# A change to a kernel

A Trainium2 kernel in raw Bass. Each change is traced through the code before it is run; then its result is given, and at the end why.

## The inputs

From the reference program:

~~~python
D_MODEL = 1024
BATCH = 1
SEQ = 1024
DEPTH = 1
DEC_BATCH = 8
DEC_SEQ = 4
PAST_LEN = 2048
PAGE_SIZE = 128
A_HEADS = 4
A_DK = 128
A_DV = 128
A_WIDTH = A_HEADS * A_DK
A_CHUNK = 64
ATT_GROUPS = ((128, 1), (512, 4), (2048, 16))
N_GROUPS = 3
G_HEADS = 4
HEAD_DIM = 128
ATT_WIDTH = N_GROUPS * G_HEADS * HEAD_DIM
ATT_BLOCK = 128
ROT_DIM = HEAD_DIM // 4
ROPE_THETA = 500000.0
SPLITS = (A_WIDTH, 2 * A_WIDTH, 3 * A_WIDTH, 4 * A_WIDTH,
          4 * A_WIDTH + ATT_WIDTH, 4 * A_WIDTH + 2 * ATT_WIDTH, 4 * A_WIDTH + 3 * ATT_WIDTH)
IN_COLS = 4 * A_WIDTH + 3 * ATT_WIDTH + 2 * D_MODEL
P_HEADS = 8
N_KEYS = 128
N_EXPERTS = N_KEYS * N_KEYS
P_QDIM = 256
P_HALF = P_QDIM // 2
P_TOPK = 16
P_BLOCK = 256
EPS = 1e-6
kernel_name = "hgrn2_dilated_window_peer_adaln_step"
_drawn_inputs = setup_inputs
def setup_inputs(seed: int = 0) -> dict:
    key = jax.random.key(seed)
    ks = iter(jax.random.split(key, 32))
    nrm = lambda shape, scale: jax.random.normal(next(ks), shape, jnp.float32) * scale
    gain = lambda shape: 1.0 + nrm(shape, 0.02)
    D = D_MODEL
    return {
        "x_prompt": nrm((BATCH, SEQ, D), 1.0),
        "x_sample": nrm((DEC_BATCH, DEC_SEQ, D), 1.0),
        "cache_kv_g1": nrm((DEPTH, DEC_BATCH, 2, G_HEADS, min(ATT_GROUPS[0][0], PAST_LEN), HEAD_DIM), 1.0),
        "cache_kv_g2": nrm((DEPTH, DEC_BATCH, 2, G_HEADS, min(ATT_GROUPS[1][0], PAST_LEN), HEAD_DIM), 1.0),
        "cache_kv_g3": nrm((DEPTH, DEC_BATCH, 2, G_HEADS, min(ATT_GROUPS[2][0], PAST_LEN), HEAD_DIM), 1.0),
        "state_hgrn": nrm((DEPTH, DEC_BATCH, A_HEADS, A_DK, A_DV), 1.0),
        "c_prompt": nrm((BATCH, D), 1.0),
        "c_sample": nrm((DEC_BATCH, D), 1.0),
        "w_ada": nrm((DEPTH, D, 6 * D), 0.5 * D ** -0.5),
        "b_ada": nrm((DEPTH, 6 * D), 0.02),
        "norm1_w": gain((DEPTH, D)),
        "norm2_w": gain((DEPTH, D)),
        "w_in": nrm((DEPTH, D, IN_COLS), D ** -0.5),
        "lb_logits": nrm((DEPTH + 1, A_WIDTH), 0.5),
        "hgrn_norm_w": gain((DEPTH, A_DV)),
        "q_norm_w": gain((DEPTH, HEAD_DIM)),
        "k_norm_w": gain((DEPTH, HEAD_DIM)),
        "w_branch_a": nrm((DEPTH, A_WIDTH, D), A_WIDTH ** -0.5),
        "w_branch_b": nrm((DEPTH, G_HEADS * HEAD_DIM, D), (G_HEADS * HEAD_DIM) ** -0.5),
        "w_out": nrm((DEPTH, D, D), D ** -0.5),
        "peer_wq": nrm((DEPTH, D, P_HEADS * P_QDIM), D ** -0.5),
        "peer_qn_w": gain((DEPTH, P_QDIM)),
        "peer_k1": nrm((DEPTH, P_HEADS, N_KEYS, P_HALF), P_HALF ** -0.5),
        "peer_k2": nrm((DEPTH, P_HEADS, N_KEYS, P_HALF), P_HALF ** -0.5),
        "peer_u": nrm((DEPTH, N_EXPERTS, D), D ** -0.5),
        "peer_v": nrm((DEPTH, N_EXPERTS, D), P_HEADS ** -0.5),
    }
def setup_inputs(seed=0):
    import zlib
    import numpy as np
    out = dict(_drawn_inputs(seed))
    spreads = {}
    factors = {'cache_kv_g1': 5.8,
     'cache_kv_g2': 5.959,
     'cache_kv_g3': 6.173,
     'norm1_w': 3.011,
     'norm2_w': 20.1,
     'hgrn_norm_w': 8.0,
     'q_norm_w': 8.0,
     'k_norm_w': 4.031,
     'peer_qn_w': 22.854}
    for name, (base, spread) in spreads.items():
        noise = np.random.default_rng([zlib.crc32(name.encode()), seed]).standard_normal(out[name].shape)
        drawn = base * np.exp(spread * noise) if base else spread * noise
        out[name] = __import__('jax').numpy.asarray(drawn.astype(out[name].dtype))
    for name, factor in factors.items():
        out[name] = (out[name] * factor).astype(out[name].dtype)
    return out
~~~

## The kernel

This version passes the check below. Parts that the changes do not touch are left out, as marked.

~~~python
import numpy as np
import concourse.bass as bass
from concourse import mybir
from contextlib import ExitStack
from dataclasses import dataclass
F32 = mybir.dt.float32
F32R = mybir.dt.float32r
U32 = mybir.dt.uint32
I32 = mybir.dt.int32
ALU = mybir.AluOpType
ACT = mybir.ActivationFunctionType
AX_X = mybir.AxisListType.X
P = 128
D = 1024
DC = D // P
SEQ = 1024
DEC_B, DEC_T, PAST = 8, 4, 2048
S_TOK = DEC_B * DEC_T
TOK = SEQ + S_TOK
HEADS, DH = 4, 128
WIDTH = HEADS * DH
GROUPS = ((128, 1), (512, 4), (2048, 16))
G = len(GROUPS)
# ... lines 24 to 26 left out
CHUNK = 32
N_CH = P // CHUNK
# ... lines 29 to 34 left out
BLOCK = 512
# ... lines 36 to 59 left out
        self.eng, self.sem, self.n = eng, sem, 0
    def link(self, ins):
        self.n += 1
        ins.then_inc(self.sem, 1)
        self.eng.wait_ge(self.sem, self.n)
def at_least(eng, sem, value):
    if value > 0:
        eng.wait_ge(sem, value)
# ... lines 68 to 88 left out
QUARTER = 32
class InWeights:
    HALF = DC // 2
# ... lines 92 to 96 left out
        sem = lambda name: nc.alloc_semaphore(name=name)
        self.raw_in = [sem("in_w0_loaded"), sem("in_w1_loaded")]
        self.split_own, self.split_done = sem("split_own"), sem("split_done")
        self.order = Order(nc.gpsimd, self.split_own)
# ... lines 101 to 116 left out
class Modulation:
    TURNS = MOD_BLOCKS + 2
    def __init__(self, nc, keep, bank, const, x, dram, first_room):
        self.nc, self.const, self.dram = nc, const, dram
        sem = lambda name: nc.alloc_semaphore(name="mod_" + name)
# ... lines 122 to 125 left out
        self.bias = keep("ada_bias", [MOD_ROWS, MOD_SLOTS, BLOCK])
# ... lines 127 to 131 left out
        self.bias_loaded = [sem(f"bias{k}_loaded") for k in range(MOD_SLOTS)]
# ... lines 133 to 147 left out
    def load_bias(self, b):
        sp = self.nc.sync
        at_least(sp, self.row_ready, b - MOD_SLOTS + 1)
        sp.dma_start(self.bias[:, b % MOD_SLOTS], self.b_dram[0:1, b * BLOCK:(b + 1) * BLOCK].broadcast_to([MOD_ROWS, BLOCK])).then_inc(self.bias_loaded[b % MOD_SLOTS], 16)
# ... lines 152 to 158 left out
    def product(self, b):
# ... lines 160 to 162 left out
        for c in range(DC):
            rows = slice(c % 4 * QUARTER, (c % 4 + 1) * QUARTER)
            ins = pe.matmul(self.acc[rows, b % 2, :], self.c_t[:, c, :], self.room(b)[:, c, :], start=(c < 4), stop=(c >= 4))
# ... lines 166 to 176 left out
    def rows(self, b):
        dve = self.nc.vector
        dve.wait_ge(self.sum_done, b + 1)
        dve.wait_ge(self.bias_loaded[b % MOD_SLOTS], 16 * (b // MOD_SLOTS + 1))
        at_least(dve, self.stored[b % 2], 16 * (b // 2))
        dve.tensor_tensor(self.out[:, b % 2, :], self.sum[:, b % 2, :], self.bias[:, b % MOD_SLOTS, :], ALU.add).then_inc(self.row_ready, 1)
# ... lines 183 to 201 left out
    def dve(self, t):
        if t - 1 >= MOD_FIRST and t - 1 < MOD_BLOCKS:
            self.rows(t - 1)
def opening_phase(nc, ph, span, const, x, modulation, in_weights, n_hi, n_lo, x_rows):
    sb, psum, sem = ph.sb, ph.psum, ph.sem
    R = MOD_ROWS
    tiles = span.full
    N = len(tiles)
    HALF = DC // 2
    rows, x_t, c_rows = sb("norm_rows", [P, N, D]), sb("x_turned", [P, DC, BLOCK]), sb("c_rows", [R, D])
    squares = n_lo[:, 0:D // BLOCK].rearrange("p c k -> p (c k)")
# ... lines 213 to 218 left out
    turned = psum("n_turned", [P, 2, HALF, P])
    c_loaded, silu_done, c_turned, c_copied, own = sem("c_loaded"), sem("silu_done"), sem("c_turned"), sem("c_copied"), sem("mod_own")
# ... lines 221 to 226 left out
    def _(sp):
# ... lines 228 to 230 left out
        for n, w, at in tiles[0:2]:
            sp.dma_start(rows[:, n, :], x_rows(at, w)).then_inc(rows_in[n], 16)
        modulation.load(1)
        for n, w, at in tiles[2:]:
            sp.dma_start(rows[:, n, :], x_rows(at, w)).then_inc(rows_in[n], 16)
# ... lines 236 to 257 left out
    def _(act):
        link = Order(act, act_own).link
        act.wait_ge(c_loaded, 32)
        nc.scalar.activation(c_rows[:], c_rows[:], ACT.Silu).then_inc(silu_done, 1)
        def measure(n):
            act.wait_ge(rows_in[n], 16)
            link(nc.scalar.activation(squares, rows[:, n, :], ACT.Square, accum_out=stat[:, n, 0:1]))
            nc.scalar.activation(stat[:, n, 1:2], stat[:, n, 0:1], ACT.Sqrt, bias=const["eps"][:], scale=1.0 / D).then_inc(root_done, 1)
# ... lines 266 to 270 left out
        for c in range(DC):
            act.wait_ge(gains_ready, c // HALF + 1)
            act.wait_ge(turned_copied, 2 * N)
            nc.scalar.activation(x_t[:, c, :], x_t[:, c, :], ACT.Identity, bias=cols[:, 0, c:c + 1], scale=cols[:, 1, c:c + 1]).then_inc(moved, 1)
    @block.tensor
    def _(pe):
        pe.wait_ge(silu_done, 1)
# ... lines 278 to 281 left out
        def turn(n):
            pe.wait_ge(rows_scaled, n + 1)
            for half in range(2):
                u = 2 * n + half
                at_least(pe, turned_copied, u - 1)
                for c in range(HALF):
                    at = (half * HALF + c) * P
                    ins = nc.tensor.transpose(turned[:, half, c, :], rows[:, n, at:at + P], const["ident"][:])
# ... lines 290 to 305 left out
    def _(dve):
        link = Order(dve, own).link
# ... lines 308 to 314 left out
        def scale(n):
            dve.wait_ge(root_done, n + 1)
            link(nc.vector.reciprocal(stat[:, n, 1:2], stat[:, n, 1:2]))
            nc.vector.tensor_scalar(rows[:, n, :], rows[:, n, :], stat[:, n, 1:2], None, ALU.mult).then_inc(rows_scaled, 1)
        def copy(n):
            for half in range(2):
                dve.wait_ge(turned_done, 2 * n + half + 1)
                nc.vector.tensor_copy(x_t[:, half * HALF:(half + 1) * HALF, n * P:(n + 1) * P], turned[:, half]).then_inc(turned_copied, 1)
# ... lines 323 to 333 left out
        for n in range(N):
# ... lines 335 to 337 left out
            if n < 2:
                modulation.rows(n)
        gains(0)
        modulation.rows(2)
# ... lines 342 to 346 left out
        modulation.rows(3)
# ... lines 348 to 391 left out
        sem = lambda name: nc.alloc_semaphore(name=name + tag)
# ... lines 393 to 404 left out
def norm_phase(nc, ph, span, beside, const, gains, n_hi, n_lo, src_rows, held, keep_rows, peer_weights=None):
    sb, psum, sem = ph.sb, ph.psum, ph.sem
    tiles = span.tiles
    N = len(tiles)
    rows = held if held is not None else sb("norm_rows", [P, 2, D])
    of_rows = lambda n, w: rows[0:w, n if held is not None else n % 2, :]
    normed = sb("normed", [P, 2, D])
# ... lines 412 to 415 left out
    squares = sb("norm_squares", [P, D])
    turned = psum("n_turned", [P, 2, DC, P])
# ... lines 418 to 423 left out
    def _(sp):
        def load(n):
            if held is None and n < N:
                _, w, at = tiles[n]
                at_least(sp, normed_done, n - 1)
                sp.dma_start(rows[0:w, n % 2, :], src_rows(at, w)).then_inc(rows_loaded[n % 2], 16)
# ... lines 430 to 437 left out
        for n, w, at in tiles:
            load(n + 2)
            if keep_rows is not None:
                sp.wait_ge(normed_done, n + 1)
                sp.dma_start(keep_rows(at, w), normed[0:w, n % 2, :]).then_inc(kept[n % 2], 16)
# ... lines 443 to 451 left out
    def _(act):
        order = Order(act, act_own)
        def measure(n):
# ... lines 455 to 458 left out
            order.link(nc.scalar.activation(squares[0:w, :], of_rows(n, w), ACT.Square, accum_out=stat[0:w, n % 2, 0:1]))
            nc.scalar.activation(stat[0:w, n % 2, 1:2], stat[0:w, n % 2, 0:1], ACT.Sqrt, bias=const["eps"][0:w, :],
                                 scale=1.0 / D).then_inc(root_done, 1)
        measure(0)
        for n, w, at in tiles:
            if n + 1 < N:
                measure(n + 1)
            if not span.split:
                act.wait_ge(turned_done, n + 1)
                nc.scalar.copy(n_hi[:, :, n * P:n * P + w], turned[:, n % 2, :, 0:w]).then_inc(copied, 1)
            beside.act(9.0)
    @block.vector
    def _(dve):
        order = Order(dve, own)
        link = order.link
        dve.wait_ge(gains.loaded, 16 * gains.loads)
        link(nc.vector.tensor_scalar(scale_p[:], scale_p[:], 1.0, None, ALU.add))
        ins = nc.vector.tensor_tensor(scale_p[:], scale_p[:], weight[:], ALU.mult)
# ... lines 477 to 482 left out
        def normalize(n):
# ... lines 484 to 489 left out
            link(nc.vector.reciprocal(stat[0:w, s, 1:2], stat[0:w, s, 1:2]))
# ... lines 491 to 493 left out
            link(nc.vector.scalar_tensor_tensor(out=normed[0:w, s, :], in0=of_rows(n, w), scalar=stat[0:w, s, 1:2],
                                                in1=gain[0:w, :], op0=ALU.mult, op1=ALU.mult))
            nc.vector.tensor_tensor(normed[0:w, s, :], normed[0:w, s, :], shift[0:w, :], ALU.add).then_inc(normed_done, 1)
        normalize(0)
        for n, w, at in tiles:
            if n + 1 < N:
                normalize(n + 1)
            if span.split:
                dve.wait_ge(turned_done, n + 1)
                part = (slice(None), slice(None), slice(n * P, n * P + w))
                link(nc.vector.tensor_copy(n_hi[part], turned[:, n % 2, :, 0:w]))
                nc.vector.tensor_tensor(n_lo[part], turned[:, n % 2, :, 0:w], n_hi[part].bitcast(F32), ALU.subtract).then_inc(copied, 1)
            beside.dve(9.0)
    @block.tensor
    def _(pe):
        for n, w, at in tiles:
            pe.wait_ge(normed_done, n + 1)
            at_least(pe, copied, n - 1)
            for c in range(DC):
                ins = nc.tensor.transpose(turned[:, n % 2, c, 0:w], normed[0:w, n % 2, c * P:(c + 1) * P], const["ident"][0:w, 0:w])
# ... lines 514 to 531 left out
class GateBlocks:
# ... lines 533 to 537 left out
    SLOTS = 3
    SPLITS = {0: (2, 0, 0), 7: (2, 1, 7), 8: (3, 0, 8), 9: (3, 1, 8)}
    def __init__(self, nc, keep, bank, span, weights, n_hi, n_lo, x, dram):
        self.nc, self.span, self.n_hi, self.n_lo, self.dram = nc, span, n_hi, n_lo, dram
        self.raw, self.w_hi, self.w_lo = weights.raw, weights.hi, weights.lo
        sem = lambda name: nc.alloc_semaphore(name="gates_" + name)
# ... lines 544 to 548 left out
        self.order = Order(nc.gpsimd, self.split_own)
        self.w_dram = x["w_in"]
        self.before = len(column_blocks(BLOCK)) - self.BLOCKS
# ... lines 552 to 568 left out
    def pool(self, t):
# ... lines 570 to 578 left out
        self.order.link(pool.tensor_copy(self.w_hi[b][:, part], self.raw[:, half]))
# ... lines 580 to 600 left out
def project_phase(nc, ph, span, beside, const, n_hi, n_lo, split_weights, ahead, x, consts, dram):
    sb, psum, sem = ph.sb, ph.psum, ph.sem
    WB = span.w_cols
    NH = WB // DH
    SLOTS = 3
    tiles = span.tiles
# ... lines 607 to 614 left out
    square = sb("qk_square", [P, NH, DH])
    sums, roots = sb("qk_sums", [P, SLOTS, NH]), sb("qk_roots", [P, SLOTS, NH])
# ... lines 617 to 695 left out
    def _(act):
        order = Order(act, act_own)
        for n, (_, kind, _) in enumerate(blocks):
            for u, s, r, (_, _, k, cost) in numbered(n):
# ... lines 700 to 703 left out
                if kind == "QK":
                    for h in range(heads):
                        ins = nc.scalar.activation(square[:, h, :], acc[:, s, h * DH:(h + 1) * DH], ACT.Square,
                                                   accum_out=sums[:, s, h:h + 1])
                    order.link(ins)
                    nc.scalar.activation(roots[:, s, 0:heads], sums[:, s, 0:heads], ACT.Sqrt, bias=const["eps"][:],
# ... lines 710 to 717 left out
    def _(dve):
        order = Order(dve, own)
        link = order.link
        done = 0
        dve.wait_ge(consts_in, 16 * (2 + sum(P // w for _, w, _ in tiles)))
        for n, (_, kind, to) in enumerate(blocks):
            for u, s, r, (tile, _, k, cost) in numbered(n):
                if not span.split:
                    beside.dve(cost)
                if kind == "QK":
# ... lines 728 to 730 left out
                    link(nc.vector.reciprocal(roots[:, s, 0:heads], roots[:, s, 0:heads]))
# ... lines 732 to 775 left out
def hgrn_phase(nc, ph, span, beside, const, x, consts, dram, state, bounds, head_w, o_a, new_state_p, new_state_s):
    sb, psum, sem = ph.sb, ph.psum, ph.sem
    tiles = span.tiles
    N = len(tiles)
    N_P = len(span.full)
    f_raw, q_in, g_in = sb("f_raw", [P, 2, HEADS, P]), sb("q_in", [P, 2, HEADS, P]), sb("g_in", [P, 2, HEADS, P])
    v_in = sb("v_in", [P, 2, WIDTH])
    forget, key, logf = sb("forget", [P, HEADS, P]), sb("key", [P, HEADS, P]), sb("logf", [P, HEADS, P])
    both = lambda name: [sb(f"{name}{k}", [P, HEADS, P]) for k in range(2)]
    e_in, e_q, e_out, e_k = both("cum"), both("cum_mid"), both("cum_end"), both("e_k")
    decay = sb("decay", [P, 2, HEADS * DEC_B])
# ... lines 787 to 794 stand in the diff
        attn_s = sb("attn_s", [S_TOK, HEADS, S_TOK])
        v_one = [a[0:S_TOK].rearrange("p h t -> p (h t)") for a in (e_k[N_P % 2], logf)]
        state_in = sb("state_in", [P, DEC_B, HEADS, P])
        state_out = sb("state_out", [P, 2, HEADS, P])
        reset_s = sb("chunk_reset_s", [P, S_TOK])
        causal_s = sb("sample_causal", [S_TOK, HEADS, S_TOK], I32)
# ... lines 801 to 806 left out
    turned = psum("k_turned", [P, HEADS, P])
    sums = psum("o_sums", [P, HEADS, P])
    scores = psum("a_scores", [P, BLOCK])
    update = psum("state_update", [P, 2, WIDTH])
    out = psum("o_out", [P, HEADS, P])
    consts_in, lb_shifted, lb_exps, s_in = sem("hgrn_consts_in"), sem("lb_shifted"), sem("lb_exps"), sem("s_state_in")
    raw_in, row_in = [sem("fq_in0"), sem("fq_in1")], [sem("gv_in0"), sem("gv_in1")]
# ... lines 814 to 819 stand in the diff
    h_t = lambda at, cols: dram["h_t"][at:at + WIDTH, cols].rearrange("(h p) t -> p h t", p=P)
    lb_dram = x["lb_logits"].rearrange("l (h p) -> p l h", p=P)
    st_dram = x["state_hgrn"][0].rearrange("b h k v -> k (b h) v")
    st_out = new_state_s[0].rearrange("b h k v -> k (b h) v")
    N_CONSTS = (5 if begins else 2) + (3 if span.samples else 0)
    block = ph.block()
    def cost(n):
        return 30.0 if n < N_P else 40.0
    @block.sync
    def _(sp):
        def load_raw(n):
            if n >= N:
                return
            _, w, at = tiles[n]
            s, cols = n % 2, slice(at, at + w)
            at_least(sp, scaled_done, n - 1)
            sp.dma_start(f_raw[:, s, :, 0:w], h_t(T_F, cols)).then_inc(raw_in[s], 16)
            sp.dma_start(q_in[:, s, :, 0:w], h_t(T_Q, cols)).then_inc(raw_in[s], 16)
        def load_rows(n):
# ... lines 839 to 842 left out
            at_least(sp, tile_done, n - 1)
            sp.dma_start(v_in[0:w, s, :], dram["h_r"][cols, R_I:R_I + WIDTH]).then_inc(row_in[s], 16)
            sp.dma_start(g_in[:, s, :, 0:w], h_t(T_G, cols)).then_inc(row_in[s], 16)
        load_raw(0)
        sp.dma_start(reset[:], consts["chunk_reset"]).then_inc(consts_in, 16)
        load_rows(0)
        sp.dma_start(causal[:].rearrange("p a b -> p (a b)"), consts["chunk_causal"]).then_inc(consts_in, 16)
        if begins:
            with nc.allow_non_contiguous_dma("one bound for each key column"):
                for l in range(2):
                    sp.dma_start(lb_pair[:, l, :], lb_dram[:, l, :]).then_inc(consts_in, 16)
                sp.dma_start(head_w[:], x["hgrn_norm_w"].rearrange("a d -> d a")).then_inc(consts_in, 16)
        if span.samples:
            sp.dma_start(reset_s[:], consts["chunk_reset_s"]).then_inc(consts_in, 16)
            sp.dma_start(causal_s[:].rearrange("p a b -> p (a b)"), consts["sample_causal"]).then_inc(consts_in, 16)
            sp.dma_start(own_row[:], consts["own_row"]).then_inc(consts_in, 16)
            sp.dma_start(state_in[:].rearrange("p b h v -> p (b h) v"), st_dram).then_inc(s_in, 16)
        load_raw(1)
        load_rows(1)
        beside.gap("sp", 4)
        beside.head("sp", 2)
# ... lines 864 to 869 stand in the diff
                    sp.wait_ge(s_row, b + 1)
                    sp.dma_start(st_out[:, b * HEADS:(b + 1) * HEADS, :], state_out[:, b % 2]).then_inc(state_stored[b % 2], 16)
                    beside.sp(cost(n) * 0.075)
# ... lines 873 to 879 stand in the diff
            sp.wait_ge(state_done, N_P * N_CH)
            sp.dma_start(new_state_p[0, 0].rearrange("h k v -> k h v"), state[:, 0]).then_inc(final_stored, 16)
            sp.wait_ge(state_stored[0], 16 * DEC_B // 2)
# ... lines 883 to 885 left out
    def _(pool):
        beside.gap("pool", 4)
        beside.head("pool", 2)
        for n, w, at in tiles:
# ... lines 890 to 893 left out
            else:
                for c in range(N_CH):
# ... lines 896 to 899 left out
    def _(act):
        order = Order(act, act_own)
# ... lines 902 to 905 left out
            nc.scalar.activation(lb_pair[:], lb_pair[:], ACT.Exp).then_inc(lb_exps, 1)
        def gates_in(n):
            if n >= N:
# ... lines 909 to 920 stand in the diff
            w = tiles[n][1]
            act.wait_ge(f_done, n + 1)
            nc.scalar.activation(logf[:, :, 0:w], forget[:, :, 0:w], ACT.Ln).then_inc(log_done, 1)
        def exps(n):
# ... lines 925 to 928 left out
            nc.scalar.activation(e_k[s][:, :, 0:w], e_q[s][:, :, 0:w], ACT.Exp, scale=-1.0)
            nc.scalar.activation(e_q[s][:, :, 0:w], e_q[s][:, :, 0:w], ACT.Exp)
            nc.scalar.activation(e_in[s][:, :, 0:w], e_in[s][:, :, 0:w], ACT.Exp)
            nc.scalar.activation(e_out[s][:, :, 0:w], e_out[s][:, :, 0:w], ACT.Exp).then_inc(exps_done, 1)
        gates_in(0)
# ... lines 934 to 942 stand in the diff
                for b in range(DEC_B):
                    beside.act(cost(n) * 0.075)
            else:
                logs(n + 1)
# ... lines 947 to 960 stand in the diff
    @block.vector
    def _(dve):
        order = Order(dve, dve_own)
        link = order.link
        nc.vector.memset(attn[:], 0.0)
        nc.vector.memset(nil[:], 0.0)
        if span.samples:
            nc.vector.memset(attn_s[:], 0.0)
        beside.head("dve", 2)
        if begins:
# ... lines 971 to 978 left out
            link(nc.vector.reciprocal(lb_sum[:], lb_sum[:]))
            link(nc.vector.tensor_tensor(lb, lb_pair[:, 0, :], lb_sum[:], ALU.mult))
            link(nc.vector.tensor_scalar(lb_rest, lb, -1.0, 1.0, ALU.mult, ALU.add))
        shape_of = lambda n: (n % 2, P, CHUNK, reset) if n < N_P else (n % 2, S_TOK, DEC_T, reset_s)
        def forgets(n):
            if n >= N:
                return
            _, w, _, _ = shape_of(n)
            dve.wait_ge(sig_done, n + 1)
            for h in range(HEADS):
                ins = nc.vector.tensor_scalar(forget[:, h, 0:w], forget[:, h, 0:w], lb_rest[:, h:h + 1], lb[:, h:h + 1],
                                              ALU.mult, ALU.add)
            ins.then_inc(f_done, 1)
            dve.wait_ge(f_done, n + 1)
            link(nc.vector.tensor_scalar(key[:, :, 0:w], forget[:, :, 0:w], -1.0, 1.0, ALU.mult, ALU.add))
        def sums_of_logs(n):
# ... lines 995 to 997 left out
            cum, cum_mid, cum_end = e_in[s], e_q[s], e_out[s]
            dve.wait_ge(log_done, n + 1)
            for h in range(HEADS):
                ins = nc.vector.tensor_tensor_scan(cum[:, h, 0:w], resets[:], logf[:, h, 0:w], 0.0, ALU.mult, ALU.add)
# ... lines 1002 to 1008 left out
        def scaled(n):
# ... lines 1010 to 1016 left out
                                            e_in[s][:, h, 0:w].rearrange("p (c t) -> p c t", t=chunk)[:, :, chunk - 1])
            link(ins)
            nc.vector.tensor_tensor(e_out[s][:, :, 0:w], e_out[s][:, :, 0:w], key[:, :, 0:w], ALU.mult)
# ... lines 1020 to 1042 stand in the diff
                if c:
                    dve.wait_ge(state_done, n * N_CH + c)
                at_least(dve, chunk_done, n * N_CH + c)
                for h in range(HEADS):
                    ins = nc.vector.scalar_tensor_tensor(
                        out=state[:, (c + 1) % 2, h, :], in0=state[:, c % 2, h, :], scalar=decay[:, s, h * N_CH + c:h * N_CH + c + 1],
                        in1=update[:, c % 2, h * P:(h + 1) * P], op0=ALU.mult, op1=ALU.add)
                ins.then_inc(state_done, 1)
                if c == 1:
# ... lines 1052 to 1066 stand in the diff
            dve.wait_ge(tile_done, n)
            for b in range(DEC_B):
                at_least(dve, update_s, b - 1)
                nc.vector.tensor_scalar(v_one[b % 2], v_in[0:S_TOK, s, :], own_row[:, b:b + 1], None, ALU.mult).then_inc(s_ones, 1)
                dve.wait_ge(update_s, b + 1)
                at_least(dve, state_stored[b % 2], 16 * (b // 2))
                for h in range(HEADS):
                    ins = nc.vector.scalar_tensor_tensor(
                        out=state_out[:, b % 2, h, :], in0=state_in[:, b, h, :], scalar=decay[:, s, h * DEC_B + b:h * DEC_B + b + 1],
# ... lines 1076 to 1081 stand in the diff
    def _(pe):
        ident, ones = const["ident"], const["ones"]
        def state_update(n, s, c):
            t = slice(c * CHUNK, (c + 1) * CHUNK)
            for h in range(HEADS):
                ins = nc.tensor.matmul(update[:, c % 2, h * P:(h + 1) * P], k_rows[t, h, :], v_in[t, s, h * P:(h + 1) * P],
                                       start=True, stop=True)
            ins.then_inc(updates_done, 1)
        def turn_keys(n):
            if n >= N:
                return
            s, w = n % 2, tiles[n][1]
            pe.wait_ge(scaled_done, n + 1)
            for h in range(HEADS):
                nc.tensor.transpose(turned[0:w, h, :], e_out[s][:, h, 0:w], ident[:])
            for h in range(HEADS):
                if n == N_P:
                    ins = nc.tensor.matmul(scores[0:S_TOK, h * S_TOK:(h + 1) * S_TOK], e_k[s][:, h, 0:S_TOK], e_q[s][:, h, 0:S_TOK],
                                           start=True, stop=True)
                    continue
                ins = nc.tensor.matmul(scores[:, h * P:(h + 1) * P], e_k[s][:, h, :], e_q[s][:, h, :], start=True, stop=True)
            ins.then_inc(pe_turned, 1)
        beside.gap("pe", 4)
        beside.head("pe", 2)
        turn_keys(0)
        for n, w, at in span.full:
            s = n % 2
            pe.wait_ge(rows_copied, n + 1)
            at_least(pe, state_done, n * N_CH)
# ... lines 1111 to 1114 left out
            at_least(pe, tile_done, n)
            nc.tensor.matmul(out[:].rearrange("p h t -> p (h t)"), nil[:, 0:P], nil[:], start=True, stop=False)
            for h in range(HEADS):
                nc.tensor.matmul(out[:, h, :], v_in[:, s, h * P:(h + 1) * P], attn[:, h, :], start=False, stop=False)
            for c in range(N_CH):
                t = slice(c * CHUNK, (c + 1) * CHUNK)
                at_least(pe, state_done, n * N_CH + c)
                at_least(pe, chunk_done, n * N_CH + c)
                for h in range(HEADS):
                    ins = nc.tensor.matmul(out[:, h, t], state[:, c % 2, h, :], e_in[s][:, h, t], start=False, stop=(c == N_CH - 1 and h == HEADS - 1))
                ins.then_inc(chunk_done, 1)
                if c + 2 < N_CH:
# ... lines 1127 to 1137 stand in the diff
            n = N_P
            s = n % 2
            pe.wait_ge(rows_copied, n + 1)
# ... lines 1141 to 1143 left out
            at_least(pe, tile_done, n)
            for h in range(HEADS):
                nc.tensor.matmul(out[:, h, 0:S_TOK], v_in[0:S_TOK, n % 2, h * P:(h + 1) * P], attn_s[:, h, :], start=True, stop=False)
# ... lines 1147 to 1149 left out
            ins.then_inc(chunk_done, N_CH)
            for b in range(DEC_B):
                pe.wait_ge(s_ones, b + 1)
                at_least(pe, s_row, b - 1)
                for h in range(HEADS):
                    ins = nc.tensor.matmul(update[:, b % 2, h * P:(h + 1) * P], k_rows[0:S_TOK, h, :],
                                           v_one[b % 2][:, h * P:(h + 1) * P], start=True, stop=True)
                ins.then_inc(update_s, 1)
# ... lines 1158 to 1164 stand in the diff
    return table[g][b][:, 0:min(GROUPS[g][1], DEC_T)]
SPREAD = 33
SPREAD_ROW = DEC_T * SPREAD + S_TOK
def spread(rows, b):
    return rows[:, :, b * DEC_T:b * DEC_T + DEC_T * SPREAD].rearrange("p h (t x) -> p h t x", x=SPREAD)[:, :, :, 0]
# ... lines 1170 to 1190 left out
def attention_phase(nc, ph, span, beside, const, consts, dram, past_keys, q_s, s_rows):
    sb, psum, sem = ph.sb, ph.psum, ph.sem
    jobs = attention_tiles(span)
    N = len(jobs)
    E = max(len(keys) for _, _, keys in jobs)
    NQ = G * WIDTH
    RING_T = 2 if span.samples else 3
# ... lines 1198 to 1204 left out
    turned = psum("att_turned", [P, RING_T, HEADS, P])
    scores = psum("att_scores", [P, HEADS, E, P])
# ... lines 1207 to 1228 left out
    def _(sp):
        qk, rows = dram["qk"], dram["h_r"]
# ... lines 1231 to 1241 left out
        def load_values(j):
# ... lines 1243 to 1247 left out
            for e, (of_key, _) in enumerate(keys):
                for at, src in of_key(rows[:, R_V + g * WIDTH:R_V + (g + 1) * WIDTH]):
# ... lines 1250 to 1287 left out
    def _(pe):
        ident = const["ident"]
        turns = [0]
        def turn(srcs):
            at_least(pe, turned_copied, turns[0] - RING_T + 1)
            for h in range(HEADS):
                ins = nc.tensor.transpose(turned[:, turns[0] % RING_T, h, :], srcs(h), ident[:])
            ins.then_inc(turned_done, 1)
            turns[0] += 1
        def score(j):
# ... lines 1298 to 1307 left out
            for h in range(HEADS):
                ins = nc.tensor.matmul(scores[:, h, 0:k, :], q_t[:, h, :], k_t[:, h, 0:k, :], start=True, stop=True)
# ... lines 1310 to 1324 left out
        def turn_queries():
            pe.wait_ge(q_rows_in, 16)
            flat = turned[:, turns[0] % RING_T].rearrange("p h t -> p (h t)")
# ... lines 1328 to 1353 left out
    def _(dve):
        order = Order(dve, own)
        link = order.link
        beside.head("dve", 2)
        dve.wait_ge(masks_in, 16)
        def mask(j):
# ... lines 1360 to 1365 left out
            for e, (_, which) in enumerate(keys):
                ins = nc.vector.tensor_tensor(masked[:, s, :, e, :], scores[:, :, e, :],
                                              masks[:, which:which + 1, :].broadcast_to([P, HEADS, P]), ALU.add)
# ... lines 1369 to 1398 left out
    def _(act):
        turns = [0]
        def copied(dst):
            act.wait_ge(turned_done, turns[0] + 1)
            nc.scalar.copy(dst, turned[:, turns[0] % RING_T]).then_inc(turned_copied, 1)
# ... lines 1404 to 1411 left out
        def exps(j):
# ... lines 1413 to 1416 left out
            for h in range(HEADS):
                ins = nc.scalar.activation(masked[:, s, h, 0:k, :], masked[:, s, h, 0:k, :], ACT.Exp, bias=top[:, s, 1, h:h + 1],
# ... lines 1419 to 1422 left out
        if pairs:
            act.wait_ge(turned_done, 1)
            nc.scalar.copy(q_s[:].rearrange("p h t -> p (h t)"),
                           turned[:, 0].rearrange("p h t -> p (h t)")[:, 0:G * HEADS * S_TOK]).then_inc(turned_copied, 1)
# ... lines 1427 to 1446 left out
def attention_constants():
# ... lines 1448 to 1460 left out
    rows = np.arange(P) % S_TOK
    b, t = rows // DEC_T, rows % DEC_T
# ... lines 1463 to 1470 left out
def merge_phase(nc, ph, span, beside, const, past_values, consts, dram, q_s, s_rows, o_b, branch_weights):
    sb, psum, sem = ph.sb, ph.psum, ph.sem
    full = span.full
    N = len(full)
# ... lines 1475 to 1480 left out
    turned = psum("ob_turned", [P, 2, HEADS, P])
# ... lines 1482 to 1485 left out
    NQ = G * HEADS
    loads = [(g, b) for g in range(G) for b in range(DEC_B)]
    if span.samples:
        past = sb("past_rows", [P, V_SLOTS, DEC_T, HEADS, DH])
        k_rows = sb("k_sample_rows", [S_TOK, NQ * DH])
# ... lines 1491 to 1499 left out
        scores = psum("scores_s", [P, G, S_TOK])
# ... lines 1501 to 1505 left out
        rows_turned, rows_copied, rows_scored = sem("s_rows_turned"), sem("s_rows_copied"), sem("s_rows_scored")
# ... lines 1507 to 1513 left out
    def _(sp):
# ... lines 1515 to 1528 left out
        if span.samples:
            sp.dma_start(k_rows[:], dram["qk"][SEQ:TOK, NQ * DH:]).then_inc(rows_in, 16)
# ... lines 1531 to 1565 left out
    def _(dve):
        order = Order(dve, own)
        link = order.link
        def merge(n):
# ... lines 1570 to 1580 left out
            link(nc.vector.reciprocal(den[:], den[:]))
# ... lines 1582 to 1589 left out
        if span.samples:
# ... lines 1591 to 1594 left out
            nc.vector.tensor_copy(k_s[:], n_turned[:, 0:NQ * S_TOK].rearrange("p (a b) -> p a b", b=S_TOK)).then_inc(rows_copied, 1)
# ... lines 1596 to 1598 left out
            s_link(nc.vector.tensor_tensor(probs[:, :, N_BACK:], scores[:], mask[:, :, N_BACK:], ALU.add))
# ... lines 1600 to 1602 left out
            s_link(nc.vector.reciprocal(stat[:, 3:4], stat[:, 2:3]))
# ... lines 1604 to 1616 left out
        for n in range(N):
# ... lines 1618 to 1623 left out
            nc.vector.tensor_copy(o_b[:, :, n * P:(n + 1) * P], turned[:, n % 2]).then_inc(out_ready, 1)
# ... lines 1625 to 1631 left out
    def _(act):
# ... lines 1633 to 1637 left out
        if span.samples:
            beside.head("act", 2)
            act.wait_ge(shift_ready, 1)
            nc.scalar.activation(probs[:], probs[:], ACT.Exp, bias=stat[:, 1:2], scale=SCALE, accum_out=stat[:, 2:3]).then_inc(exps_ready, 1)
# ... lines 1642 to 1653 left out
    def _(pe):
        ident = const["ident"]
        if span.samples:
            beside.head("pe", 2)
            pe.wait_ge(rows_in, 16)
            for j in range(NQ):
                ins = nc.tensor.transpose(n_turned[:, j * S_TOK:(j + 1) * S_TOK], k_rows[:, j * DH:(j + 1) * DH], ident[0:S_TOK, 0:S_TOK])
            ins.then_inc(rows_turned, 1)
            pe.wait_ge(rows_copied, 1)
            for g in range(G):
                for h in range(HEADS):
                    ins = nc.tensor.matmul(scores[h * S_TOK:(h + 1) * S_TOK, g, :], q_s[:, g * HEADS + h, :],
# ... lines 1666 to 1691 left out
        for n in range(N):
# ... lines 1693 to 1699 left out
            for h in range(HEADS):
                ins = nc.tensor.transpose(turned[:, n % 2, h, :], merged[:, n % 2, h, :], ident[:])
# ... lines 1702 to 1707 left out
def branch_phase(nc, ph, span, beside, const, x, dram, o_a, o_b, mix, new_kv_p, new_kv_s, weights, out_weights):
    sb, psum, sem = ph.sb, ph.psum, ph.sem
# ... lines 1710 to 1716 left out
    gates_in = [sem("branch_g0_in"), sem("branch_g1_in")]
# ... lines 1718 to 1722 left out
    def _(sp):
        def load(m):
# ... lines 1725 to 1731 left out
            for j in range(2):
                at = T_GATE + j * D + m * P
                sp.dma_start(gates[:, s, j, :], dram["h_t"][at:at + P, first:first + T]).then_inc(gates_in[s], 16)
# ... lines 1735 to 1747 left out
    def _(act):
# ... lines 1749 to 1759 left out
        for m in range(DC):
            act.wait_ge(gates_in[m % 2], 32 * (m // 2 + 1))
# ... lines 1762 to 1767 left out
    def _(dve):
        order = Order(dve, own)
        for m in range(DC):
# ... lines 1771 to 1773 left out
            for j in range(2):
# ... lines 1775 to 1777 left out
                order.link(ins) if j else ins.then_inc(part_done, 1)
# ... lines 1779 to 1781 left out
    def _(pe):
        for m in range(DC):
            s = m % 2
            pe.wait_ge(w_in[s], 32 * (m // 2 + 1))
            for j, o in enumerate((o_a, o_b)):
# ... lines 1787 to 1794 left out
    sb, psum, sem = ph.sb, ph.psum, ph.sem
    tiles = span.tiles
    N = len(tiles)
# ... lines 1798 to 1869 left out
def query_phase(nc, ph, span, beside, const, x, dram, n_hi, n_lo, next_gains, weights):
    sb, psum, sem = ph.sb, ph.psum, ph.sem
    tiles = span.tiles
    N = len(tiles)
    N_P = len(span.full)
    T = span.count
# ... lines 1876 to 1878 left out
    SLOTS = 2
# ... lines 1880 to 1888 left out
    square = sb("peer_q_square", [P, 2, T])
# ... lines 1890 to 1892 left out
    sums = psum("peer_q_sums", [P, N])
    scores = psum("peer_scores", [P, 2, BLOCK])
    turned = psum("peer_keys_turned", [P, 2, P])
# ... lines 1896 to 1917 left out
    def _(sp):
# ... lines 1919 to 1934 left out
        def rest(h):
            for n, w, at in tiles:
                sp.wait_ge(score_copied, h * N + n + 1)
                if w == P:
                    for e in range(2):
                        row = ((at // 64 + e) * PH + h) * 64
                        sp.dma_start(dram["scores"][row:row + 64, :], stage[e * 64:(e + 1) * 64, n, :]).then_inc(stored[n], 16)
                else:
                    row = SEQ * PH + h * S_TOK
                    sp.dma_start(dram["scores"][row:row + w, :], stage[0:w, n, :]).then_inc(stored[n], 16)
# ... lines 1945 to 1952 left out
    def _(pool):
        order = Order(pool, split_own)
# ... lines 1955 to 1998 left out
                    ins = nc.tensor.matmul(sums[0:w, n:n + 1], square[:, j, n * P:n * P + w], const["ones"][:, 0:1],
                                           start=(j == 0), stop=(j == 1))
# ... lines 2001 to 2013 left out
    def _(dve):
        dve.wait_ge(key_w_in, 16)
        def query(h, j):
            u = 2 * h + j
            if j == 0:
# ... lines 2019 to 2021 left out
                nc.vector.tensor_tensor(keys_t[:, h % 2], turned[:], key_w[:].unsqueeze(2).broadcast_to([P, 2, P]), ALU.mult).then_inc(key_copied, 1)
# ... lines 2023 to 2027 left out
        def norm(h):
            dve.wait_ge(roots_done, h + 1)
            at_least(dve, score_copied, h * N)
            nc.vector.reciprocal(stat[:, 1, 0:N_P], stat[:, 0, 0:N_P]).then_inc(rstd_done, 1)
            if span.samples:
                nc.vector.reciprocal(stat[0:S_TOK, 1, N_P:], stat[0:S_TOK, 0, N_P:]).then_inc(rstd_done, 1)
# ... lines 2034 to 2044 left out
    def _(act):
        def squares(h, j):
# ... lines 2047 to 2208 left out
class Experts:
    def __init__(self, nc, keep, bank, const, x, dram, y_p, y_s):
        self.nc, self.const, self.x, self.dram, self.y_p, self.y_s = nc, const, x, dram, y_p, y_s
        sem = lambda name: nc.alloc_semaphore(name="expert_" + name)
# ... lines 2213 to 2268 left out
    def load_scores(self, q, s):
# ... lines 2270 to 2274 left out
        sp.dma_start(self.score_pair[:, s].rearrange("p a b -> p (a b)"), self.dram["scores"][row:row + P, :]).then_inc(self.scores_in[s], 16)
# ... lines 2276 to 2341 left out
        before = self.slots[part][1]
# ... lines 2343 to 2352 left out
        dve, link = self.nc.vector, self.dve_order.link
# ... lines 2354 to 2400 left out
        dve, link = self.nc.vector, self.dve_order.link
# ... lines 2402 to 2446 left out
        act, link = self.nc.scalar, self.act_order.link
# ... lines 2448 to 2480 left out
    def sum_part(self, part):
# ... lines 2482 to 2487 left out
        for c in range(2):
            for s in range(2):
                rows = self.rows_of(part, s)[:, D + c * 512:D + (c + 1) * 512]
# ... lines 2491 to 2527 left out
class Phase:
# ... lines 2529 to 2535 left out
    def sem(self, name, start=0):
        self.held.append(self.nc.alloc_semaphore(name=name + self.tag))
        if start:
            self.nc.sync.sem_inc(self.held[-1], start)
        return self.held[-1]
    def block(self):
        return self.ctx.enter_context(self.nc.Block(no_gpsimd_drain=self.busy))
def build(nc, x, consts, outs):
# ... lines 2544 to 2560 left out
    with ExitStack() as whole:
# ... lines 2562 to 2570 left out
        keep = lambda name, shape, dt=F32: whole.enter_context(nc.sbuf_tensor(name, shape, dt))
        bank = lambda name, shape: whole.enter_context(nc.psum_tensor(name, shape, F32))
        const = {"ident": keep("ident", [P, P]), "zeros": keep("zeros", [P, P]), "ones": keep("ones", [P, P]),
                 "eps": keep("eps", [P, 1]), "gelu_a": keep("gelu_a", [P, 1]), "iota16": keep("iota16", [P, TOPK]),
                 "ready": nc.alloc_semaphore(name="consts_ready")}
        state = keep("hgrn_state", [P, 2, HEADS, P])
        bounds, head_w = keep("hgrn_bounds", [P, 2, HEADS]), keep("hgrn_head_w", [P, 1])
        consts_phase(nc, lambda name: nc.alloc_semaphore(name=name), const)
        def front(span, beside, busy, opening, first_gains):
            T, N = span.count, len(span.tiles)
# ... lines 2581 to 2589 left out
            with ExitStack() as late:
                with ExitStack() as early:
                    with ExitStack() as gated:
# ... lines 2593 to 2623 left out
                        o_a = held(early, "o_a", [P, HEADS, T], side="right")
# ... lines 2625 to 2706 left out
~~~

## The check

Each version is built for the chip and then run in the instruction-level simulator with its race detector on. The run must end, and the outputs must be finite and agree with the reference within bounds. A version can fail by a data race, a semaphore race, a deadlock, NaN or inf, wrong values, a read of memory that it has not written, or a refusal by the build. The simulator fills memory that was never written with NaN and refuses most reads of bytes that still belong to an earlier tile. The race detector takes semaphore waits and drains, with what follows from them, as order. Queue order serves between TensorE's matmuls and transposes, except in the row-tile case below; on another engine it does not order a compute instruction's write after an earlier compute instruction's read, whatever the distance. It also counts as data races, when nothing orders them, two engines on one PSUM bank and 32-partition quadrant, reads included; two matmuls from different row tiles of one tiling mode into one bank and quadrant; and two Pool instructions in which different Q7 cores both read or both write the same 16 partitions, the cores being counted from each operand's start partition. A wait on an engine's compute instruction covers its earlier compute instructions. Most reads of SBUF or PSUM bytes last written under another tensor's name are refused, padding included.

## Change 1, to the kernel above

~~~diff
--- before.py
+++ after.py
@@ -787,8 +787,7 @@
     k_rows = sb("k_rows", [P, HEADS, P])
     attn = sb("attn", [P, HEADS, P])
     nil = sb("nil", [CHUNK, BLOCK], mybir.dt.bfloat16)
-    square, root, rstd = key, forget, forget
-    normed = logf
+    square, root = e_q, e_k
     reset = sb("chunk_reset", [P, P])
     causal = sb("chunk_causal", [P, HEADS, P], I32)
     if span.samples:
@@ -814,6 +813,7 @@
     sig_done, f_done, log_done, cum_done, exps_done = sem("sig_done"), sem("f_done"), sem("log_done"), sem("cum_done"), sem("exps_done")
     scaled_done, pe_turned, rows_copied, updates_done = sem("scaled_done"), sem("k_turned_done"), sem("k_rows_copied"), sem("updates_done")
     chunk_done, state_done, squares, sums_done, roots_done = sem("o_chunk_done"), sem("state_done"), sem("o_squares"), sem("o_sums_done"), sem("o_roots_done")
+    silu_done = sem("silu_done")
     tile_done, s_row, update_s, s_ones = sem("o_tile_done"), sem("s_row_ready"), sem("s_update_done"), sem("s_ones_ready")
     state_stored, final_stored = [sem("state_stored0"), sem("state_stored1")], sem("p_state_stored")
     dve_own, act_own, cleared = sem("hgrn_dve_own"), sem("hgrn_act_own"), sem("hgrn_cleared")
@@ -864,6 +864,7 @@
         for n, w, at in tiles:
             if n:
                 load_rows(n + 1)
+            load_raw(n + 2)
             beside.sp(cost(n) * (0.2 if w == S_TOK else 0.4))
             if w == S_TOK:
                 for b in range(DEC_B):
@@ -873,7 +874,6 @@
             else:
                 for c in range(N_CH):
                     beside.sp(cost(n) * 0.1)
-            load_raw(n + 2)
             beside.sp(cost(n) * 0.2)
             beside.gap("sp", 1)
         if span.samples:
@@ -909,12 +909,11 @@
                 return
             s, w = n % 2, tiles[n][1]
             act.wait_ge(raw_in[s], 32 * (n // 2 + 1))
-            at_least(act, tile_done, n - 1)
             nc.scalar.activation(forget[:, :, 0:w], f_raw[:, s, :, 0:w], ACT.Sigmoid).then_inc(sig_done, 1)
         def silus(n):
             s, w = n % 2, tiles[n][1]
             act.wait_ge(row_in[s], 32 * (n // 2 + 1))
-            order.link(nc.scalar.activation(g_in[:, s, :, 0:w], g_in[:, s, :, 0:w], ACT.Silu))
+            nc.scalar.activation(g_in[:, s, :, 0:w], g_in[:, s, :, 0:w], ACT.Silu).then_inc(silu_done, 1)
         def logs(n):
             if n >= N:
                 return
@@ -934,9 +933,9 @@
         beside.gap("act", 1)
         logs(0)
         exps(0)
+        gates_in(1)
         beside.gap("act", 1)
         for n, w, at in tiles:
-            gates_in(n + 1)
             beside.act(cost(n) * (0.2 if w == S_TOK else 0.4))
             if w == S_TOK:
                 silus(n)
@@ -947,14 +946,14 @@
                 beside.act(cost(n) * 0.1)
                 beside.act(cost(n) * 0.1)
                 exps(n + 1)
+                gates_in(n + 2)
                 silus(n)
                 for c in range(2, N_CH):
                     beside.act(cost(n) * 0.1)
-            act.wait_ge(scaled_done, min(n + 2, N))
             act.wait_ge(chunk_done, (n + 1) * N_CH)
-            nc.scalar.activation(square[:, :, 0:w], out[:, :, 0:w], ACT.Square).then_inc(squares, 1)
+            nc.scalar.activation(square[n % 2][:, :, 0:w], out[:, :, 0:w], ACT.Square).then_inc(squares, 1)
             act.wait_ge(sums_done, n + 1)
-            nc.scalar.activation(root[:, :, 0:w], sums[:, :, 0:w], ACT.Sqrt, bias=const["eps"][:, :],
+            nc.scalar.activation(root[n % 2][:, :, 0:w], sums[:, :, 0:w], ACT.Sqrt, bias=const["eps"][:, :],
                                  scale=1.0 / DH).then_inc(roots_done, 1)
             beside.act(cost(n) * 0.2)
             beside.gap("act", 1)
@@ -1020,23 +1019,34 @@
             nc.vector.tensor_tensor(e_in[s][:, :, 0:w], e_in[s][:, :, 0:w], q_in[:, s, :, 0:w], ALU.mult)
             nc.vector.tensor_tensor(e_q[s][:, :, 0:w], e_q[s][:, :, 0:w], q_in[:, s, :, 0:w], ALU.mult)
             nc.vector.tensor_tensor(e_k[s][:, :, 0:w], e_k[s][:, :, 0:w], key[:, :, 0:w], ALU.mult).then_inc(scaled_done, 1)
+        def leave(n, s, w):
+            dve.wait_ge(chunk_done, (n + 1) * N_CH)
+            dve.wait_ge(silu_done, n + 1)
+            nc.vector.scalar_tensor_tensor(out=o_a[:, :, n * P:n * P + w], in0=out[:, :, 0:w], scalar=head_w[:, 0:1],
+                                           in1=g_in[:, s, :, 0:w], op0=ALU.mult, op1=ALU.mult).then_inc(tile_done, 1)
         def head_norm(n, s, w):
+            rstd = root[s][:, :, 0:w]
             dve.wait_ge(roots_done, n + 1)
-            link(nc.vector.reciprocal(rstd[:, :, 0:w], root[:, :, 0:w]))
-            link(nc.vector.scalar_tensor_tensor(out=normed[:, :, 0:w], in0=out[:, :, 0:w], scalar=head_w[:, 0:1],
-                                                in1=rstd[:, :, 0:w], op0=ALU.mult, op1=ALU.mult))
-            nc.vector.tensor_tensor(o_a[:, :, n * P:n * P + w], normed[:, :, 0:w], g_in[:, s, :, 0:w], ALU.mult).then_inc(tile_done, 1)
+            link(nc.vector.reciprocal(rstd, rstd))
+            dve.wait_ge(tile_done, n + 1)
+            nc.vector.tensor_tensor(o_a[:, :, n * P:n * P + w], o_a[:, :, n * P:n * P + w], rstd, ALU.mult)
+        def rows(n):
+            if n >= N:
+                return
+            w = tiles[n][1]
+            into, which, got = (attn, causal, scores[:]) if n < N_P else (attn_s, causal_s, scores[0:S_TOK, 0:HEADS * S_TOK])
+            dve.wait_ge(pe_turned, n + 1)
+            nc.vector.tensor_copy(k_rows[0:w], turned[0:w])
+            nc.vector.copy_predicated(into[:], which[:], got.rearrange("p (h t) -> p h t", h=HEADS)).then_inc(rows_copied, 1)
         forgets(0)
         if not begins:
             dve.wait_ge(consts_in, 16 * N_CONSTS)
         sums_of_logs(0)
         scaled(0)
+        forgets(1)
+        rows(0)
         for n, w, at in span.full:
             s = n % 2
-            dve.wait_ge(pe_turned, n + 1)
-            nc.vector.tensor_copy(k_rows[:], turned[:])
-            nc.vector.copy_predicated(attn[:], causal[:], scores[:].rearrange("p (h t) -> p h t", h=HEADS)).then_inc(rows_copied, 1)
-            forgets(n + 1)
             beside.dve(cost(n) * 0.4)
             for c in range(N_CH):
                 dve.wait_ge(updates_done, n * N_CH + (c + 1))
@@ -1052,15 +1062,15 @@
                     sums_of_logs(n + 1)
                 if c == 3:
                     scaled(n + 1)
+                    forgets(n + 2)
                 beside.dve(cost(n) * 0.1)
+            leave(n, s, P)
+            rows(n + 1)
             head_norm(n, s, P)
             beside.dve(cost(n) * 0.2)
         if span.samples:
             n = N_P
             s = n % 2
-            dve.wait_ge(pe_turned, n + 1)
-            nc.vector.tensor_copy(k_rows[0:S_TOK], turned[0:S_TOK])
-            nc.vector.copy_predicated(attn_s[:], causal_s[:], scores[0:S_TOK, 0:HEADS * S_TOK].rearrange("p (h t) -> p h t", h=HEADS)).then_inc(rows_copied, 1)
             beside.dve(cost(n) * 0.2)
             dve.wait_ge(s_in, 16)
             dve.wait_ge(row_in[s], 32 * (n // 2 + 1))
@@ -1076,6 +1086,7 @@
                         in1=update[:, b % 2, h * P:(h + 1) * P], op0=ALU.mult, op1=ALU.add)
                 ins.then_inc(s_row, 1)
                 beside.dve(cost(n) * 0.075)
+            leave(n, s, S_TOK)
             head_norm(n, s, S_TOK)
             beside.dve(cost(n) * 0.2)
     @block.tensor
@@ -1127,11 +1138,11 @@
                     pe.wait_ge(state_done, n * N_CH + (c + 1))
                     state_update(n, s, c + 2)
                 beside.pe(cost(n) * 0.1)
+            turn_keys(n + 1)
             pe.wait_ge(squares, n + 1)
             at_least(pe, roots_done, n)
-            nc.tensor.matmul(sums[:].rearrange("p h t -> p (h t)"), ones[:], square[:].rearrange("p h t -> p (h t)"),
+            nc.tensor.matmul(sums[:].rearrange("p h t -> p (h t)"), ones[:], square[s][:].rearrange("p h t -> p (h t)"),
                              start=True, stop=True).then_inc(sums_done, 1)
-            turn_keys(n + 1)
             beside.pe(cost(n) * 0.2)
             beside.gap("pe", 1)
         if span.samples:
@@ -1158,7 +1169,7 @@
                 beside.pe(cost(n) * 0.075)
             pe.wait_ge(squares, n + 1)
             for h in range(HEADS):
-                ins = nc.tensor.matmul(sums[:, h, 0:S_TOK], ones[:], square[:, h, 0:S_TOK], start=True, stop=True)
+                ins = nc.tensor.matmul(sums[:, h, 0:S_TOK], ones[:], square[s][:, h, 0:S_TOK], start=True, stop=True)
             ins.then_inc(sums_done, 1)
             beside.pe(cost(n) * 0.2)
 def cached(table, g, b):
~~~

### Trace

1. The hunks, in order.
- H1: `square, root = e_q, e_k` (two-slot lists); `rstd` and `normed` aliases removed.
- H2: new semaphore `silu_done`.
- H3/H4: `load_raw(n + 2)` moves to the top of the SP tile loop; `f_raw`, `q_in`, `scaled_done`, `raw_in`.
- H5: `gates_in` loses `at_least(act, tile_done, n - 1)`; `silus` increments `silu_done` instead of linking.
- H6: `gates_in(1)` after `exps(0)`; `gates_in(n + 1)` leaves the loop top.
- H7: `gates_in(n + 2)` after `exps(n + 1)`; the `scaled_done` wait goes; Square writes `e_q[n % 2]`, Sqrt writes `e_k[n % 2]`.
- H8: new `leave` (reads PSUM `out`, `g_in`, writes `o_a`, increments `tile_done`), new `head_norm`, new `rows`; `forgets(1)`, `rows(0)` before the loop.
- H9: `forgets(n + 2)`, `leave(n)`, `rows(n + 1)` in the loop; the sample copy is removed.
- H10: `leave` for the sample tile.
- H11/H12: `turn_keys(n + 1)` moves before the `sums` matmul, which reads `square[s]`.

2. `load_raw(n + 2)` waits `scaled_done >= n + 1` and overwrites slot n % 2. `scaled(n)` increments on its last instruction, after reading `q_in`, and DVE waited `sig_done` earlier, which covers the Sigmoid read of `f_raw`. For n = 0, `scaled(0)` precedes the loop, so the wait is met. The next load into a slot needs `scaled(n + 2)`, which follows ACT's `raw_in` wait, so the counts 32, 64 stay unambiguous.

3. `gates_in(1)` writes `forget`. Does anything order it after the earlier reads? The readers are `logs(0)` on ACT (`log_done`) and `link(nc.vector.tensor_scalar(key..., forget...))` on DVE. `exps(0)` precedes it; its wait is in lines left out, and `cum_done` is declared for the sums that follow `dve.wait_ge(log_done, n + 1)` and the key link. The printed Exps read `e_q`, which those sums write, so that dependency exists and carries both reads. The same holds for `gates_in(n + 2)` after `exps(n + 1)`. The removed `tile_done` wait guarded `rstd`/`root` in `forget`, which no longer live there.

4. `forgets(1)` follows `scaled(0)` on DVE. `scaled(0)` reads `key` in `tensor_tensor(e_out..., key...)` and in `tensor_tensor(e_k..., key...).then_inc(scaled_done, 1)`. `forgets(1)` then writes `key` in its last line. Is that write ordered after those reads? Before it stand `dve.wait_ge(sig_done, 2)` and `dve.wait_ge(f_done, 2)`. `f_done` is incremented by `forgets(1)`'s own fourth `tensor_scalar` on DVE, issued after `scaled(0)`. A wait on an engine's compute instruction covers its earlier compute instructions, so the reads are covered. `forgets(n + 2)` after `scaled(n + 1)` closes by the same line.

5. Square into `e_q[n % 2]`, for n = 0: `act.wait_ge(chunk_done, 4)`. The latest earlier accesses are DVE's write in `scaled(0)` and the `scores` matmuls of `turn_keys(0)`. PE waited `scaled_done >= 1`, and the chunk matmuls come after `turn_keys(0)` on PE, so `chunk_done` covers both. `exps(1)` uses slot 1. Sqrt into `e_k[0]` waits `sums_done >= 1`, later still on PE.

6. Reuse by tile n + 2. `sums_of_logs(n + 2)` writes `e_q[s]` after `head_norm(n)` waited `roots_done >= n + 1`, which follows the `sums` matmul's read. `exps(n + 2)` writes `e_k[s]`, which the last line of `head_norm(n)` reads with no increment. That read precedes `sums_of_logs(n + 2)` on DVE, so the dependency of step 3 covers it.

7. `leave(0)` and the Square of tile 0. ACT runs `act.wait_ge(chunk_done, (n + 1) * N_CH)` and then `activation(square[n % 2]..., out[:, :, 0:w], ACT.Square).then_inc(squares, 1)`. DVE runs `dve.wait_ge(chunk_done, (n + 1) * N_CH)`, `dve.wait_ge(silu_done, n + 1)` and then `scalar_tensor_tensor(..., in0=out[:, :, 0:w], ...)`. `out` is `[P, HEADS, P]` fp32: 512 × 4 = 2048 bytes a partition, one bank, and both reads span all four quadrants.

8. Does anything order these two reads? `silus(0)` is issued before the Square on ACT, so `silu_done >= 1` covers only earlier ACT work. DVE's latest other waits before `leave(0)` that reach ACT are `log_done` 2, the exps of tile 1 and `sig_done` 3, all issued before `silus(0)`. `leave` does not wait on `squares` or `roots_done`; `dve.wait_ge(roots_done, n + 1)` now stands in `head_norm`, after `leave`. In the other direction, the Square has lost its `scaled_done` wait and waits on neither `tile_done` nor anything after `leave(0)`. The `beside` calls interleave other work whose bodies are left out; the printed lines give no order. Before the change, the DVE read of `out` stood behind `roots_done`, which follows the Square. The Trainium skill, page "PSUM — Partial Sum Buffer", states that two engines on one bank and quadrant collide, a ScalarE read against a VectorE read included, and the check counts this as a data race. Both engines are released by the same `chunk_done` value of 4, on tile 0 and on every later tile, including the sample tile.

9. PE's rewrite of `out` for tile n + 1 waits `tile_done >= n + 1`, which now covers only `leave(n)`. ACT's read is covered separately by `pe.wait_ge(squares, n + 1)` at the end of trip n. Closed.

10. `rows(n + 1)` writes `k_rows` and `attn` after `pe_turned >= n + 2`. `turn_keys(n + 1)` follows all of tile n's `state_update` and `attn` matmuls on PE, so their reads are covered. `turn_keys(n + 1)` rewrites `turned` and `scores` after `rows_copied >= n + 1`, taken at the top of trip n. For the last full tile, `rows(N_P)` takes `attn_s`, `causal_s` and width 32, matching the removed block.

11. Is there a cycle? `forgets(n + 2)` needs `gates_in(n + 2)`, which needs `raw_in` from `load_raw(n + 2)`, now issued at the top of trip n behind `load_rows(n + 1)` (`tile_done >= n`). `leave(n - 1)` supplies that without further dependence. `turn_keys(n + 1)` needs `scaled(n + 1)` at c = 3, which needs `exps(n + 1)`, issued before the Square. `head_norm` waits `tile_done >= n + 1`, already incremented by `leave(n)`. No cycle appears among these waits.

12. Sample tile. `v_one` uses `e_k[N_P % 2]`, also the new `root`. The Sqrt waits `sums_done`, issued on PE after the `update_s` matmuls that read `v_one`. `leave` has one PSUM tensor input, which is legal. The arithmetic `out * head_w * g * rstd` only changes order. The final `o_a` write has no increment; the phase end is left out.

13. Weighing. Steps 2 to 6 and 9 to 12 close. Steps 7 and 8 leave ACT's Square and DVE's `leave` reading the PSUM bank of `out` with no wait between them, on every schedule, first on tile 0 of the first `hgrn_phase`. The forecast is a data race of the PSUM bank kind.

Verdict before the run: it fails with a data race (chance of passing: 7 in 100).

### Result

The version failed with a data race.

~~~text
PsumBankConflict: PSUM bank conflict (core 0): DVE READ(o_out_p) and the earlier Activation READ(o_out_p) both use PSUM bank 7, partitions 0-31, and nothing orders them: the earlier instruction is Activation instruction #196 and engine DVE is only synchronized with Activation instructions through #195.
Prior Instruction I-3018 : ACT Activation wait:S[o_chunk_done_p]>=4 out=[dt.float32@cum_mid0_p_set:[[512, 128], [1, 512]]] in=[dt.float32@o_out_p_set:[[512, 128], [1, 512]], 0, 1, 0] func=ActivationFunctionType.Square  update:S[o_squares_p]++1
Current Instruction I-3189 : DVE TensorScalarPtr wait:S[silu_done_p]>=1 out=[dt.float32@o_a_p_set:[[2048, 128], [512, 4], [1, 128]]] in=[dt.float32@o_out_p_set:[[512, 128], [1, 512]], dt.float32@hgrn_head_w_set:[[1, 128], [1, 1]], dt.float32@g_in_p_set:[[1024, 128], [1, 512]]] op0=AluOpType.mult reverse0=False op1=AluOpType.mult reverse1=False apply_transpose=False is_tensor_scalar_addr=False is_scalar_tensor_tensor=True is_tensor_tensor_scan=False negate_second_output=False  update:S[o_tile_done_p]++1
~~~

## Trying a fix

Step 8 found it: bank 7 is `out`; Activation #196 is `I-3018`, the Square released at chunk count 4, and DVE `I-3189` is `leave`, whose `silu_done` wait reaches only #195. DVE must wait on the Square; `leave` serves full and sample tiles.

~~~diff
--- before.py
+++ after.py
@@ -1023,4 +1023,5 @@
             dve.wait_ge(chunk_done, (n + 1) * N_CH)
             dve.wait_ge(silu_done, n + 1)
+            dve.wait_ge(squares, n + 1)
             nc.vector.scalar_tensor_tensor(out=o_a[:, :, n * P:n * P + w], in0=out[:, :, 0:w], scalar=head_w[:, 0:1],
                                            in1=g_in[:, s, :, 0:w], op0=ALU.mult, op1=ALU.mult).then_inc(tile_done, 1)
~~~

Each Square increments `squares` once, so `n + 1` orders `leave(n)` after that read. The Square needs `chunk_done` and ACT work issued earlier, nothing after `leave(n)`, so the printed waits form no cycle; the old `roots_done` wait was stronger. PE still waits for both readers before rewriting `out`. The risk left is a fault hidden behind this one, likely in the reused `e_q` and `e_k` or in left-out `beside` work. Chance of passing: 88 in 100.

The patched version passed the check.

The run confirms that a wait on `squares` orders the two reads, and that no second fault stood behind them in the check; the patched version was not run on a chip. This is a cure. It gives up the overlap of `leave` with the Square, while `leave` still stands before `roots_done`. The `chunk_done` and `silu_done` waits in `leave` are now implied: the Square follows both on ScalarE.

## Why change 1 failed

The rule comes from the check and from the Trainium skill, page "PSUM — Partial Sum Buffer": two engines on one bank and quadrant collide, two reads included. In the original kernel `dve.wait_ge(roots_done, n + 1)` stood before VectorE's read, and the Sqrt that increments `roots_done` follows the Square. A chip would be harmed too: where the reads overlap, the page reports status 1004 and mostly wrong data for the readers.

The trace in hindsight. The forecast was right. Step 8 decided it, on the one-bank size from step 7. One detail of step 8 is wrong as worded: the `chunk_done` value is 4 on tile 0 only, and `(n + 1) * N_CH` on tile n, though both engines do wait for the same value on every tile. Step 11's "without further dependence" is too strong: `leave(n - 1)` itself waits on `chunk_done` and `silu_done`, and `silus(n - 1)` stands behind `gates_in(n + 1)` on ACT. That call needs `load_raw(n + 1)`, issued one trip earlier on SP, so the finding of no cycle stands. Step 8's reservation about the unprinted `beside` bodies is settled for the reported pair: they gave it no order. Steps 3 and 6 rested on the left-out wait in `exps`, inferred from `cum_done`, and step 12 on the left-out phase end. The patched version passes with those places unchanged, so the checker accepts them; on a chip, not run.

To carry over. When an access to a PSUM tile is moved, list the other engines' accesses to that bank and quadrant, reads included. For each, find a wait or a chain of waits, in either direction, that puts one access after the completion of the other. A shared wait on the producing matmul orders neither reader against the other.
